# A change to a kernel

A Trainium2 kernel in Tile. Each change is traced through the code before it is run; then its result is given, and at the end why.

## The inputs

From the reference program:

~~~python
D_MODEL = 1024
BATCH = 1
SEQ = 256
DEPTH = 2
CHUNK = 64
Q_BLOCK = 128
ROPE_THETA = 10000.0
RMS_EPS = 1e-6
D_FF = 2816
DA_HEADS = 4
DA_HEAD_DIM = 64
DA_V_DIM = 2 * DA_HEAD_DIM
DA_WIDTH = DA_HEADS * DA_V_DIM
ML_HEADS = 4
ML_QK_DIM = 64
ML_V_DIM = 128
ML_WIDTH = ML_HEADS * ML_V_DIM
ML_CONV = 4
ML_QK_COLS = 2 * ML_HEADS * ML_QK_DIM
MIX_WIDTH = DA_WIDTH + ML_WIDTH
COLS = (DA_HEADS * 2 * DA_HEAD_DIM, DA_HEADS * 2 * DA_HEAD_DIM, DA_WIDTH,
        ML_QK_COLS, ML_WIDTH, ML_WIDTH, 2 * ML_HEADS)
SPLIT_IDX = tuple(int(s) for s in np.cumsum(COLS)[:-1])
IN_COLS = int(sum(COLS))
kernel_name = 'hybrid_diffattn_mlstm_macaron'
_drawn_inputs = setup_inputs
def setup_inputs(seed: int = 0) -> dict:
    key = jax.random.key(seed)
    ks = jax.random.split(key, 13)
    f32 = jnp.float32
    x = jax.random.normal(ks[0], (BATCH, SEQ, D_MODEL), f32)
    ffn_w_in = jax.random.normal(ks[1], (DEPTH, 2, D_MODEL, 2 * D_FF), f32) * D_MODEL ** -0.5
    ffn_w_out = jax.random.normal(ks[2], (DEPTH, 2, D_FF, D_MODEL), f32) * D_FF ** -0.5
    norm_gains = 1.0 + 0.05 * jax.random.normal(ks[3], (DEPTH, 6, D_MODEL), f32)
    mix_w_in = jax.random.normal(ks[4], (DEPTH, D_MODEL, IN_COLS), f32) * D_MODEL ** -0.5
    mix_w_out = jax.random.normal(ks[5], (DEPTH, MIX_WIDTH, D_MODEL), f32) * MIX_WIDTH ** -0.5
    da_lambda = 0.1 * jax.random.normal(ks[6], (DEPTH, 4, DA_HEAD_DIM), f32)
    da_subln_g = 1.0 + 0.05 * jax.random.normal(ks[7], (DEPTH, DA_V_DIM), f32)
    ml_conv_w = jax.random.normal(ks[8], (DEPTH, ML_CONV, ML_QK_COLS), f32) * ML_CONV ** -0.5
    ml_conv_b = 0.01 * jax.random.normal(ks[9], (DEPTH, ML_QK_COLS), f32)
    ml_gate_b = jnp.concatenate([
        0.1 * jax.random.normal(ks[10], (DEPTH, ML_HEADS), f32),
        jax.random.uniform(ks[11], (DEPTH, ML_HEADS), f32, minval=3.0, maxval=6.0)], axis=-1)
    ml_norm_g = 1.0 + 0.05 * jax.random.normal(ks[12], (DEPTH, ML_V_DIM), f32)
    return {'x': x, 'ffn_w_in': ffn_w_in, 'ffn_w_out': ffn_w_out, 'norm_gains': norm_gains,
            'mix_w_in': mix_w_in, 'mix_w_out': mix_w_out, 'da_lambda': da_lambda,
            'da_subln_g': da_subln_g, 'ml_conv_w': ml_conv_w, 'ml_conv_b': ml_conv_b,
            'ml_gate_b': ml_gate_b, 'ml_norm_g': ml_norm_g}
def setup_inputs(seed=0):
    import zlib
    import numpy as np
    out = dict(_drawn_inputs(seed))
    spreads = {}
    factors = {'ml_conv_b': 7.249}
    for name, (base, spread) in spreads.items():
        noise = np.random.default_rng([zlib.crc32(name.encode()), seed]).standard_normal(out[name].shape)
        drawn = base * np.exp(spread * noise) if base else spread * noise
        out[name] = __import__('jax').numpy.asarray(drawn.astype(out[name].dtype))
    for name, factor in factors.items():
        out[name] = (out[name] * factor).astype(out[name].dtype)
    return out
~~~

## The kernel

This version passes the check below. Parts that the changes do not touch are left out, as marked.

~~~python
import contextlib
import math
import numpy as np
import concourse.bass as bass
from concourse import mybir
F32 = mybir.dt.float32
F32R = mybir.dt.float32r
AF = mybir.ActivationFunctionType
ALU = mybir.AluOpType
AX = mybir.AxisListType
PSUM = bass.MemoryType.PSUM
P = 128
D = 1024
S = 256
NT = S // P
L = 2
DFF = 2816
NC_FF = DFF // 256
KT = D // P
CH = P
EPS = 1e-6
BIG = -1.0e30
DEFER = 3
AHEAD = 2
AT = (0, 2, 6, 6, 7, 22, 24, 24, 24, 24, 36, 31, 24, 38, 34, 40, 40, 52, 52, 57, 61, 60, 61, 67, 67, 69, 71, 78, 74, 74, 78, 84)
FIRST = """W5 T000 T001 A000 A001 B000 B001 W1 T002 T003 H00 L00 A002 A003 B002 B003 W1 M000 H01 L01
# ... lines 27 to 29 left out
SCRATCH = 1024
FILL = 896
CFILL = 384
PIECES_FFN = 3 * NC_FF
MIX_GROUPS = (1536, 0, 512, 2048, 1024, 2560)
PIECES_MIX = 2 * len(MIX_GROUPS) + 4
PIECES_LAYER = 2 * PIECES_FFN + PIECES_MIX
C1 = (("wg", (L, KT, 8)), ("rope", (2, NT, 64)), ("convw", (L, 4, 4)), ("convb", (L, 4)),
      ("gda", (L,)), ("gml", (L,)), ("gateb", (L, 8)))
def _lam_init(l):
    return 0.8 - 0.6 * math.exp(-0.3 * l)
def _pack(inp):
# ... lines 42 to 47 left out
    def ffn(at, l, f):
        a = w_in[l, f].reshape(2, 4, P, 2, NC_FF, 256)
        a = a.transpose(4, 0, 2, 1, 3, 5).reshape(NC_FF, 2, P, 2048)
        b = w_out[l, f].reshape(NC_FF, 2, P, D).transpose(0, 2, 1, 3).reshape(NC_FF, P, 2048)
        order = [a[0, 0], a[0, 1]]
        for c in range(1, NC_FF):
            order += [a[c, 0], a[c, 1], b[c - 1]]
        for piece in order + [b[NC_FF - 1]]:
            w[at] = piece
            at += 1
    for l in range(L):
        at = l * PIECES_LAYER
        ffn(at, l, 0)
        at += PIECES_FFN
        for n, lo in enumerate(MIX_GROUPS):
            a = m_in[l][:, lo:lo + 512].reshape(2, 4, P, 512).transpose(0, 2, 1, 3)
            w[at + 2 * n:at + 2 * n + 2] = a.reshape(2, P, 2048)
# ... lines 65 to 78 left out
    inv = (f32(10000.0) ** (-np.arange(0, 64, 2, dtype=f32) / f32(64))).astype(f32)
    ang = np.arange(S, dtype=f32)[:, None] * inv[None, :]
    cos, sin = np.cos(ang).astype(f32), np.sin(ang).astype(f32)
    rope = np.stack([np.concatenate([cos, cos], 1), np.concatenate([-sin, sin], 1)])
    s = np.arange(P)[:, None]
    j = np.arange(P)[None, :]
    mask = np.where((s // CH == j // CH) & (s <= j), 0.0, BIG).astype(f32)
    first = (np.arange(S) % CH == 0)
    scan = np.stack([np.where(first, 0.0, 1.0), np.where(first, BIG, 0.0)]).astype(f32)
    def everywhere(v):
        return np.broadcast_to(np.asarray(v).reshape(1, -1), (P, np.asarray(v).size))
# ... lines 90 to 102 left out
class _Trunk:
    def __init__(self, tc, a, out, pools):
        self.tc, self.nc, self.a, self.out = tc, tc.nc, a, out
        self.const, self.wr, self.wl, self.wh, self.tr, self.k2, self.k4, self.ded, self.hp, self.sm, self.ps = pools
        self.piece_at = 0
        self.n = 0
        self.turns = []
        self.halves = 0
        self.lend = True
    def name(self, s):
        self.n += 1
        return f"{s}_{self.n}"
    TAGS = {"kwn": ("kwn", 2), "aT0": ("aT0", 1), "aT1": ("aT1", 1)}
    for _n in ("nat", "ra", "rb", "rv", "tmp", "y", "so", "xg"):
        TAGS[_n] = ("ev", 5)
    def t2(self, nm, shape=(P, 512), dt=F32):
        tag, bufs = self.TAGS.get(nm, ("k2", 4))
        return self.k2.tile(list(shape), dt, tag=tag, bufs=bufs, name=self.name(nm))
    def t4(self, nm, shape):
        return self.k4.tile(list(shape), F32, tag="k4", name=self.name(nm))
    def small(self, nm, shape, bufs=None):
        return self.sm.tile(list(shape), F32, tag=nm, name=self.name(nm))
    def junk_tile(self, n=512):
        return self.k2.tile([P, n], mybir.dt.bfloat16, tag="junk", bufs=2, name=self.name("junk"))
    def bank(self, tag, shape=(P, 512)):
        return self.ps.tile(list(shape), F32, tag=tag, name=self.name(tag))
    def bank_pin(self, shape=(P, 512)):
        return self.ps.tile(list(shape), F32, tag="pin", bufs=2, name=self.name("pin"))
    def bank_tr(self, shape=(P, 512)):
        return self.ps.tile(list(shape), F32, tag="ptr", bufs=2, name=self.name("ptr"))
    def bank_bk(self, shape=(P, 512)):
        return self.ps.tile(list(shape), F32, tag="bk", bufs=4, name=self.name("bk"))
    def constants(self):
        t = self.const.tile([P, P + L * 3 * KT], F32, name="c_0")
        self.nc.scalar.dma_start(t, self.a["c0"])
        self.ident, self.gpre = t[:, 0:P], t[:, P:]
    def constants_mix(self):
        nc, a = self.nc, self.a
        c1 = self.const.tile([P, sum(math.prod(v) for _, v in C1)], F32, name="c_1")
        self.after(nc.sync.dma_start(c1, a["c1"]), [self.load])
        at = 0
        for name, shape in C1:
            n = math.prod(shape)
            dims = " ".join("abc"[:len(shape)])
            v = c1[:, at:at + n].rearrange(f"p ({dims}) -> p {dims}", **dict(zip("abc", shape)))
            setattr(self, name, v)
            at += n
        self.scan = self.const.tile([100, 2, S], F32, name="c_scan")
        self.after(nc.sync.dma_start(self.scan.rearrange("p a b -> p (a b)"), a["scan"]), [self.load])
        for l in range(L):
            nc.gpsimd.tensor_scalar(self.gda[:, l:l + 1], self.gda[:, l:l + 1], 1.0 - _lam_init(l), None, op0=ALU.mult)
        nc.gpsimd.tensor_scalar(self.gml, self.gml, 0.5, None, op0=ALU.mult)
        self.wgc = self.const.tile([P, L, KT, 16], F32R, name="c_wgc")
        ia = nc.scalar.activation(self.wgc[:, :, :, 0:8], self.wg, AF.Copy)
        iv = nc.vector.tensor_tensor(self.wgc[:, :, :, 8:16], self.wg, self.wgc[:, :, :, 0:8].bitcast(F32), op=ALU.subtract)
        self.fold = self.const.tile([16, 8], F32, name="c_fold")
        self.after(nc.vector.tensor_tensor(self.fold, self.ident[0:16, 0:8], self.ident[0:16, 8:16], op=ALU.add), [iv])
        mraw = self.t2("mraw", (P, P))
        self.after(nc.sync.dma_start(mraw, a["mask"]), [self.load])
        self.mask = self.const.tile([P, P], F32R, name="c_mask")
        self.identr = self.const.tile([P, P], F32R, name="c_identr")
        nc.scalar.activation(self.mask, mraw, AF.Copy)
        self.after(nc.scalar.activation(self.identr, self.ident, AF.Copy), [ia])
        lamv = self.t2("lamv", (P, L, 4, 64))
        self.after(nc.sync.dma_start(lamv.rearrange("p l a b -> p l (a b)"), a["lam"].partition_broadcast(P)), [self.load])
        prod = self.t2("lamp", (P, L, 2, 64))
        nc.vector.tensor_tensor(prod, lamv[:, :, 0::2, :], lamv[:, :, 1::2, :], op=ALU.mult)
        sums = self.const.tile([P, L, 2], F32, name="c_lams")
        nc.vector.tensor_reduce(sums, prod, axis=AX.X, op=ALU.add)
        self.lamsum = sums
        self.neglam = self.const.tile([P, L], F32, name="c_neglam")
        self.g2 = self.ded.tile([P, NT, 2, 4, 32], F32, name="g2")
        nc.gpsimd.memset(self.g2, 0.0)
        self.hot = self.const.tile([100, 4], F32, name="c_hot")
        ih = nc.vector.tensor_reduce(self.hot, self.ident[0:100].rearrange("p (a b) -> p b a", a=4)[:, 0:4, :], axis=AX.X,
                                     op=ALU.add)
        self.after(ih, [iv])
        self.ul = self.ded.tile([100, S], F32R, name="ul")
        nc.gpsimd.memset(self.ul.bitcast(F32), 0.0)
        for p in (64, 96):
            nc.gpsimd.memset(self.ul[p:p + 4].bitcast(F32), 1.0)
        self.md = self.ded.tile([100, NT, 4, P], F32R, name="md")
        nc.gpsimd.memset(self.md.bitcast(F32), 0.0)
        for t in range(NT):
            i = nc.scalar.activation(self.md[0:36, t], self.hot[0:36].unsqueeze(2).broadcast_to([36, 4, P]), AF.Copy)
            self.after(i, [ia])
        self.hotp = self.const.tile([36, 2, P], F32R, name="c_hotp")
        self.after(nc.vector.tensor_copy(self.hotp.rearrange("p a (b d) -> p (a b) d", b=2),
                                         self.hot[0:36].unsqueeze(2).broadcast_to([36, 4, 64])), [iv])
        self.qk = self.ded.tile([P, 4, S], F32, name="qk")
        self.qd = self.ded.tile([P, 2, CH], F32, name="qd")
        self.vx = self.ded.tile([P, NT, 4, P + 1], F32, name="vx")
        self.wt = self.ded.tile([P, NT, 2, 2, P], F32, name="wt")
        nc.gpsimd.memset(self.vx, 1.0)
        self.xpad = self.ded.tile([P, 4, S + 3], F32, name="xpad")
        nc.gpsimd.memset(self.xpad[:, :, 0:3], 0.0)
    def after(self, ins, others):
        for o in others:
            self.tc.add_manual_dep(ins.ins, o.ins.name, mybir.DependencyInfo(
                mybir.DependencyClass.NoSync, mybir.DependencyReason.DATA), reason="turn")
    def table(self, name, last=None):
        self.loaded = self.nc.scalar.preload_act_table_set(name)
        self.after(self.loaded, self.users + ([last] if last else []))
        self.users = []
    def func(self, *args, **kw):
        i = self.nc.scalar.activation(*args, **kw)
        self.after(i, [self.loaded])
        self.users.append(i)
        return i
    def piece(self):
        parts = self.begin_piece()
        return [parts(), parts()]
    def begin_piece(self):
        nc, i = self.nc, self.piece_at
        self.piece_at += 1
        raw = self.raw_tile(i)
        self.load = nc.sync.dma_start(raw.rearrange("p a b -> p (a b)"), self.a["w"][i])
        js = iter(range(2))
        def part():
            j = next(js)
            lo, hi = self.half_tiles(i, j)
            ia = nc.scalar.activation(hi, raw[:, j], AF.Copy)
            iv = nc.vector.tensor_tensor(lo, raw[:, j], hi.bitcast(F32), op=ALU.subtract)
            for oa, ov in self.turns.pop(0) if self.turns else ():
                self.after(ia, [oa] if oa else [])
                self.after(iv, [ov] if ov else [])
            return hi, lo
        return part
    def half_tiles(self, i, j):
        pools = (self.k4, "k4", self.k4, "k4") if self.lend and self.halves % 10 in (2, 5, 8) else (self.wl, "wl", self.wh, "wh")
        self.halves += 1
        return [pools[n].tile([P, 1024], F32R, tag=pools[n + 1], name=f"{nm}_{i}_{j}") for n, nm in ((0, "wl"), (2, "wh"))]
    def raw_tile(self, i):
        return self.wr.tile([P, 2, 1024], F32, tag="wr", name=f"wr_{i}")
    def start(self):
        nc, a = self.nc, self.a
        sp, act = nc.sync, nc.scalar
        def load_x(q, t, hf, c=slice(0, 512)):
            q.dma_start(self.x[t][:, hf * 512 + c.start:hf * 512 + c.stop], a["x"][t, hf][:, c])
        def load_w(q, i, k, n=1):
            if k == 0:
                self.early[i] = self.raw_tile(i)
            q.dma_start(self.early[i].rearrange("p a b -> p (a b)")[:, k * 512:(k + n) * 512].rearrange("p (k c) -> p k c", k=n),
                        a["w"][i].rearrange("a b -> (a b)").rearrange("(k p c) -> p k c", k=4, p=P)[:, k:k + n])
        self.constants()
        load_x(sp, 0, 0, slice(0, 256))
        load_x(sp, 0, 0, slice(256, 512))
        load_w(act, 0, 0)
        load_w(sp, 0, 1)
# ... lines 252 to 260 left out
    def first_chunk(self, pins, xT):
        nc = self.nc
        ptr, th, tl, hi, lo = {}, {}, {}, {}, {}
        def T(t, hf, k):
            if k % 2 == 0:
                bank = (self.bank_pin if hf else self.bank_bk)((P, 4, P)) if k else self.bank_tr((P, 4, P))
                for j in range(k, k + 2):
                    ptr[t, hf, j] = bank[:, j, :]
            if k == 0:
                th[t, hf] = self.tr.tile([P, 4, P], F32R, tag="th", name=self.name("th"))
                tl[t, hf] = self.tr.tile([P, 4, P], F32R, tag="tl", name=self.name("tl"))
                xT[t].append((th[t, hf], tl[t, hf]))
            at = (4 * hf + k) * P
            nc.tensor.transpose(ptr[t, hf, k], self.x[t][:, at:at + P], self.ident)
        def gain(hf, k):
            return self.gpre[:, 4 * hf + k:4 * hf + k + 1]
        def A(t, hf, k):
            nc.scalar.activation(th[t, hf][:, k], ptr[t, hf, k], AF.Copy, scale=gain(hf, k))
        def B(t, hf, k):
            nc.vector.scalar_tensor_tensor(tl[t, hf][:, k], ptr[t, hf, k], gain(hf, k), th[t, hf][:, k].bitcast(F32),
                                           op0=ALU.mult, op1=ALU.subtract)
        def raw(i, k):
            return self.early[i].rearrange("p a b -> p (a b)")[:, k * 512:(k + 1) * 512]
        def H(i, k):
            if k % 2 == 0:
                lo[i, k // 2], hi[i, k // 2] = self.half_tiles(i, k // 2)
            self.cast = nc.scalar.activation(self.cols({k // 2: (hi[i, k // 2], lo[i, k // 2])}, k)[0], raw(i, k), AF.Copy)
        def L(i, k):
            wh, wl = self.cols({k // 2: (hi[i, k // 2], lo[i, k // 2])}, k)
            self.split = nc.vector.tensor_tensor(wl, raw(i, k), wh.bitcast(F32), op=ALU.subtract)
        def M(t, i, k):
            wh, wl = self.cols({k // 2: (hi[i, k // 2], lo[i, k // 2])}, k)
            xh, xl = th[t, i][:, k], tl[t, i][:, k]
            start, stop = (i, k) == (0, 0), (i, k) == (1, 3)
            nc.tensor.matmul(pins[t], xh, wh, start=start, stop=False)
            nc.tensor.matmul(pins[t], xl, wh, start=False, stop=False)
            nc.tensor.matmul(pins[t], xh, wl, start=False, stop=stop)
        ops = dict(T=T, A=A, B=B, H=H, L=L, M=M, W=self.warm)
        for step in FIRST.split():
            ops[step[0]](*(int(c) for c in step[1:]))
    def warm(self, n):
        bank = self.bank_bk()
        for _ in range(n):
            self.nc.tensor.matmul(bank, self.zero[:, 0:P], self.zero, start=True, stop=True)
    @staticmethod
    def cols(piece, k):
        c = slice((k % 2) * 512, (k % 2) * 512 + 512)
        hi, lo = piece[k // 2]
        return hi[:, c], lo[:, c]
    def mm3(self, ps, xh, xl, wh, wl, start, stop):
        mm = self.nc.tensor.matmul
        mm(ps, xh, wh, start=start, stop=False)
        mm(ps, xh, wl, start=False, stop=False)
        mm(ps, xl, wh, start=False, stop=stop)
    def rsqrt(self, ss, width=1):
        r = self.small(f"rs{width}", (P, width))
        self.nc.gpsimd.tensor_tensor(r, ss, self.half[:, :width], op=ALU.pow)
        return r
    def prenorm(self, t, gi):
        return [self.prenorm_half(t, gi, hf) for hf in range(2)]
    def prenorm_half(self, t, gi, hf):
        nc, x = self.nc, self.x[t]
        ptr = self.bank_tr((P, 4, P))
        for k in range(4):
            nc.tensor.transpose(ptr[:, k, :], x[:, (4 * hf + k) * P:(4 * hf + k + 1) * P], self.ident)
        xg = self.t2("xg", (P, 4, P))
        th = self.tr.tile([P, 4, P], F32R, tag="th", name=self.name("th"))
        tl = self.tr.tile([P, 4, P], F32R, tag="tl", name=self.name("tl"))
# ... lines 329 to 331 left out
        iv = nc.vector.tensor_tensor(tl, xg, th.bitcast(F32), op=ALU.subtract)
        self.last = (ia, iv)
        return th, tl
    def square(self, t, hf, ss):
        return self.nc.scalar.activation(self.junk_tile(), self.x[t][:, hf * 512:hf * 512 + 512], AF.Square,
                                         scale=1.0 / 32, accum_out=ss[:, hf:hf + 1])
    def rstd(self, t):
        ss = self.small("ss", (P, 2))
        for hf in range(2):
            self.square(t, hf, ss)
        return self.rsqrt_sum(ss, EPS)
    def rsqrt_sum(self, ss, eps):
        s1 = self.small("s1", (P, 1))
        self.nc.vector.scalar_tensor_tensor(s1, ss[:, 0:1], eps, ss[:, 1:2], op0=ALU.add, op1=ALU.add)
        return self.rsqrt(s1)
    def load_gpost(self, gi):
        g = self.const.tile([P, D], F32, tag="gpost", bufs=1, name=self.name("gpost"))
        self.after(self.nc.sync.dma_start(g, self.a["gpost"][gi].partition_broadcast(P)), [self.load])
        return g
    def postnorm(self, t, po, g, half, store=False):
        nc, x = self.nc, self.x[t]
        ss = self.small("ssp", (P, 2))
        tmp = [self.t2("tmp") for _ in range(2)]
        def square(hf):
            return nc.scalar.activation(self.junk_tile(), po[hf], AF.Square, scale=1.0 / (16 if half else 32),
                                        accum_out=ss[:, hf:hf + 1])
        def scaled(hf):
            nc.vector.tensor_tensor(tmp[hf], po[hf], g[:, hf * 512:hf * 512 + 512], op=ALU.mult)
        square(0)
        scaled(0)
        ia = square(1)
        r = self.rsqrt_sum(ss, EPS * (4 if half else 1))
        scaled(1)
        for lo, n in ((0, 512), (512, 256), (768, 256)) if store else ((0, 512), (512, 512)):
            c, k = slice(lo, lo + n), slice(lo % 512, lo % 512 + n)
            iv = nc.vector.scalar_tensor_tensor(x[:, c], tmp[lo // 512][:, k], r, x[:, c], op0=ALU.mult, op1=ALU.add)
            if store:
                (nc.scalar if lo == 512 else nc.sync).dma_start(self.out[t][:, c], x[:, c])
        return ia, iv
    def run(self, phases):
        xT, r, last = [], [], []
        def enter(t, ph):
            xT.append(self.prenorm(t, ph))
            last.append(self.last)
        region = contextlib.ExitStack()
        post = []
        for ph in range(phases):
            half = ph % 3 != 1
            now = (xT, r)
            seen = 0
            self.turns = [[], [], [], [], last[:1], post] if ph else []
            for step in (self.ffn if half else self.mixer)(now, ph):
                if step == "second":
                    enter(1, ph)
                    r.append(self.rstd(1))
                    self.turns = [last[1:]] * 6
                elif step == "running":
                    region.close()
                elif step == "middle":
                    if ph == 0:
                        self.constants_mix()
                elif step == "ending":
                    region.enter_context(self.tc.manual_schedule(engines={mybir.EngineType.PE}))
                elif step == "next":
                    if ph + 1 < phases:
                        xT, r, last = [], [], []
                        enter(0, ph + 1)
                else:
                    post = [self.postnorm(seen, step[1], step[2], half, ph + 1 == phases)]
                    seen += 1
                    if seen == NT and ph + 1 < phases:
                        r.append(self.rstd(0))
        region.close()
    def ffn_hidden(self, pin, r):
        nc = self.nc
        sil = self.t2("sil", (P, 256))
        self.func(sil, pin[:, 0:256], AF.Silu, scale=r)
        h = self.t2("h", (P, 256))
        nc.vector.scalar_tensor_tensor(h, pin[:, 256:512], r, sil, op0=ALU.mult, op1=ALU.mult)
        return h
    def ffn_split(self, h):
        nc = self.nc
        ptr = self.bank_tr((P, 2, P))
        for k in range(2):
            nc.tensor.transpose(ptr[:, k, :], h[:, k * P:(k + 1) * P], self.ident)
        hh = self.hp.tile([P, 2, P], F32R, tag="hh", name=self.name("hh"))
        hl = self.hp.tile([P, 2, P], F32R, tag="hl", name=self.name("hl"))
        nc.scalar.activation(hh, ptr, AF.Copy)
        nc.vector.tensor_tensor(hl, ptr, hh.bitcast(F32), op=ALU.subtract)
        return hh, hl
    def ffn_evac(self, pin, r):
        return self.ffn_split(self.ffn_hidden(pin, r))
    def ffn(self, pre, gi_post):
        xT, r = pre
        def in_piece(t, kh, pin, w):
            xh, xl = xT[t][kh]
            for k in range(4):
                self.mm3(pin, xh[:, k, :], xl[:, k, :], *self.cols(w, k),
                         start=kh == 0 and k == 0, stop=kh == 1 and k == 3)
        def out_part(c, t, h, wo):
            hh, hl = h[t]
            for hf in range(2):
                for k in range(2):
                    self.mm3(po[t][hf], hh[:, k, :], hl[:, k, :], *self.cols(wo, 2 * k + hf),
                             start=c == 0 and k == 0, stop=c == NC_FF - 1 and k == 1)
        po, pend = None, []
        if not xT:
            xT += [[], []]
            pins = [self.bank_bk() for _ in range(NT)]
            self.piece_at = 2
            with self.tc.manual_schedule(engines={mybir.EngineType.PE, mybir.EngineType.Activation, mybir.EngineType.DVE}):
                self.first_chunk(pins, xT)
            self.turns = [[(self.cast, self.split)]]
            for t in range(NT):
                ss = self.small("ss", (P, 2))
                for hf in range(2):
                    self.after(self.square(t, hf, ss), [self.cast])
                r.append(self.rsqrt_sum(ss, EPS))
            h = [self.ffn_evac(pins[t], r[t]) for t in range(NT)]
            begin = 1
        else:
            w0 = [self.piece(), self.piece()]
            w1 = [self.piece()]
            pa, pa1 = self.bank_pin(), self.bank_pin()
            in_piece(0, 0, pa, w0[0])
            in_piece(0, 1, pa, w0[1])
            ha = self.ffn_hidden(pa, r[0])
            yield "second"
            in_piece(0, 0, pa1, w1[0])
            ha = self.ffn_split(ha)
            pb = self.bank_pin()
            in_piece(1, 0, pb, w0[0])
            in_piece(1, 1, pb, w0[1])
            yield "running"
            w1.append(self.piece())
            in_piece(0, 1, pa1, w1[1])
            hb = self.ffn_evac(pb, r[1])
            pend = [(0, [ha, hb], self.piece())]
            pb1 = self.bank_pin()
            ha1 = self.ffn_evac(pa1, r[0])
            in_piece(1, 0, pb1, w1[0])
            in_piece(1, 1, pb1, w1[1])
            po = [[self.bank_bk() for _ in range(2)] for _ in range(NT)]
            for t in range(NT):
                out_part(0, t, *pend[0][1:])
            pend = []
            h = [ha1, self.ffn_evac(pb1, r[1])]
            begin = 2
        for c in range(begin, NC_FF):
            ws = [self.piece(), self.piece()]
            pend.append((c - 1, h, self.piece()))
            if c == 3:
                g = self.load_gpost(gi_post)
                yield "middle"
            pins = [self.bank_pin() for _ in range(NT)]
            for kh in range(2):
                for t in range(NT):
                    in_piece(t, kh, pins[t], ws[kh])
            if c == NC_FF - 1:
                break
            h = [self.ffn_evac(pins[t], r[t]) for t in range(NT)]
            if len(pend) == DEFER - 1 or po is None:
                if po is None:
                    po = [[self.bank_bk() for _ in range(2)] for _ in range(NT)]
                cc, hc, wo = pend.pop(0)
                for t in range(NT):
                    out_part(cc, t, hc, wo)
        yield "ending"
        h = [self.ffn_evac(pins[0], r[0]), None]
        pend.append((c, h, self.piece()))
        out_part(pend[0][0], 0, *pend[0][1:])
        h[1] = self.ffn_evac(pins[1], r[1])
        for p in pend[1:]:
            out_part(p[0], 0, *p[1:])
        yield "done", po[0], g
        for p in pend[:-1]:
            out_part(p[0], 1, *p[1:])
        yield "next"
        out_part(pend[-1][0], 1, *pend[-1][1:])
        yield "done", po[1], g
    def mixer(self, pre, gi_post):
        m = _Mixer(self, pre, gi_post // 3)
        ws = [self.piece(), self.piece()]
        self.lend = False
        ws1 = [self.piece()]
        pins, pins1 = [self.bank_pin()], [self.bank_pin()]
        m.part(0, 0, pins[0], ws[0])
        m.part(0, 1, pins[0], ws[1])
        m.gate_part(0)
        m.conv_input(0, pins[0])
        yield "second"
        m.part(0, 0, pins1[0], ws1[0])
        m.conv_input_t(0)
        pins.append(self.bank_pin())
        ws1.append(self.piece())
        m.gate_part(1)
        gpost = []
        m.traverse(self, pins[1], ws, pins1, ws1, lambda: gpost.append(self.load_gpost(gi_post)))
        gpost = gpost[0]
        self.lend = True
        ws = [self.piece() for _ in range(4)]
        po = [[self.bank_bk() for _ in range(2)] for _ in range(NT)]
        def outp(t, part, hf):
            for k in range(4):
                yh, yl = m.yT[t][part]
                self.mm3(po[t][hf], yh[:, k, :], yl[:, k, :], *self.cols(ws[2 * part + k // 2], 2 * (k % 2) + hf),
                         start=part == 0 and k == 0, stop=part == 1 and k == 3)
        outp(0, 0, 0)
        m.outputs_ml(0)
        outp(0, 0, 1)
        outp(0, 1, 0)
        m.outputs_ml(1)
        outp(0, 1, 1)
        yield "done", po[0], gpost
        outp(1, 0, 0)
        outp(1, 0, 1)
        yield "next"
        outp(1, 1, 0)
        outp(1, 1, 1)
        yield "done", po[1], gpost
    def lambdas(self):
        nc = self.nc
        self.func(self.lamsum, self.lamsum, AF.Exp)
        for i in range(L):
            n = self.neglam[:, i:i + 1]
            nc.vector.tensor_tensor(n, self.lamsum[:, i, 1:2], self.lamsum[:, i, 0:1], op=ALU.subtract)
            nc.vector.tensor_scalar(n, n, -_lam_init(i), None, op0=ALU.add)
class _Mixer:
    def __init__(self, tr, pre, l):
        self.tr, self.l = tr, l
        self.xT, self.r = pre
        self.yT = [[None, None] for _ in range(NT)]
        self.conved = None
        self.rot, self.qkT, self.so, self.p = [], [], [], {}
        self.aT, self.lsum, self.hn, self.y = [None] * NT, [None] * NT, [None] * NT, [None] * NT
        nc = tr.nc
        self.T, self.mm, self.act = nc.tensor.transpose, nc.tensor.matmul, nc.scalar.activation
        self.stt, self.tt = nc.vector.scalar_tensor_tensor, nc.vector.tensor_tensor
        self.ts = nc.vector.tensor_scalar
    def traverse(self, tr, pin, ws, pins1, ws1, load_gpost):
        steps = [(lambda k=k: self.part_step(1, k // 4, k % 4, pin, ws[k // 4])) for k in range(8)]
        late = {8: [lambda: self.conv_input(1, pin)]}
        def group(evac, pieces, pins, order=((0, 0), (0, 1), (1, 0), (1, 1))):
            for kh, t in order:
                for k in range(4):
                    steps.append(lambda t=t, kh=kh, k=k: self.part_step(t, kh, k, pins(t), pieces[kh]))
                if kh == 1:
                    late.setdefault(len(steps), []).append(lambda t=t: evac(pins(t), t))
        def new_bank():
            banks = {}
            def get(t):
                if t not in banks:
                    banks[t] = tr.bank_pin()
                return banks[t]
            return get
        b1 = {0: pins1[0]}
        def pin1(t):
            if t not in b1:
                b1[t] = tr.bank_pin()
            return b1[t]
        group(self.rope, ws1, pin1, order=((1, 0), (0, 1), (1, 1)))
        casts = []
        for evac in (self.rope, self.values_ml, self.values_da, self.output_gate):
            at = len(steps)
            pieces = [[None, None], [None, None]]
            for kh in range(2):
                begin = []
                for j in range(2):
                    def cast(kh=kh, j=j, pieces=pieces, begin=begin):
                        if not begin:
                            begin.append(tr.begin_piece())
                        pieces[kh][j] = begin[0]()
                    casts.append((at + 8 * kh + 2 * j, cast))
            group(evac, pieces, new_bank())
        stages = {}
        for at, stage in self.stages():
            stages.setdefault(at, []).append(stage)
        stages.setdefault(50, []).append(load_gpost)
        for s in range(len(steps) + 1):
            while casts and casts[0][0] <= s + AHEAD:
                casts.pop(0)[1]()
            for f in late.get(s, []) + stages.get(s, []):
# ... lines 614 to 616 left out
    def stages(self):
        return zip(AT, (
            self.gate_copy,
            self.gate_inputs,
# ... lines 621 to 651 left out
    def part(self, t, kh, pin, w):
        for k in range(4):
            self.part_step(t, kh, k, pin, w)
    def part_step(self, t, kh, k, pin, w):
        xh, xl = self.xT[t][kh]
        self.tr.mm3(pin, xh[:, k, :], xl[:, k, :], *self.tr.cols(w, k), start=kh == 0 and k == 0, stop=kh == 1 and k == 3)
    def transposed(self, a, tag="ptr"):
        ptr = self.tr.bank_tr((P, 4, P)) if tag == "ptr" else self.tr.bank_bk((P, 4, P))
        for b in range(4):
            self.T(ptr[:, b, :], a[:, b * P:(b + 1) * P], self.tr.ident)
        return ptr
    def hilo(self, ptr, gain):
        th = self.tr.tr.tile([P, 4, P], F32R, tag="th", name=self.tr.name("yh"))
        tl = self.tr.tr.tile([P, 4, P], F32R, tag="tl", name=self.tr.name("yl"))
        self.act(th, ptr, AF.Copy, scale=gain)
        self.stt(tl, ptr, gain, th.bitcast(F32), op0=ALU.mult, op1=ALU.subtract)
        return th, tl
    def conv_input(self, t, pin):
        tr = self.tr
        if t == 0:
            self.xpad = tr.xpad
        nat = tr.t2("nat")
        with tr.tc.high_priority():
            self.act(nat, pin, AF.Copy, scale=self.r[t])
        self.nat = nat
    def conv_input_t(self, t):
        self.act(self.xpad[:, :, 3 + t * P:3 + (t + 1) * P], self.transposed(self.nat), AF.Copy)
    def conv(self, blocks):
        tr, l = self.tr, self.l
        if self.conved is None:
            self.conved = tr.t4("conv", (P, 4, S))
        conv = self.conved
        for b in blocks:
            self.act(conv[:, b, :], self.xpad[:, b, 0:S], AF.Identity, scale=tr.convw[:, l, b, 0:1],
                     bias=tr.convb[:, l, b:b + 1])
            for j in range(1, 4):
                self.stt(conv[:, b, :], self.xpad[:, b, j:j + S], tr.convw[:, l, b, j:j + 1], conv[:, b, :],
                         op0=ALU.mult, op1=ALU.add)
    def conv_silu(self):
        tr, conv = self.tr, self.conved
        tr.func(tr.qk, conv, AF.Silu)
        self.q, self.kT = tr.qk[:, 0:2, :], tr.qk[:, 2:4, :]
        tr.table("exp_and_others")
    def gate_part(self, t):
        tr, l, mm = self.tr, self.l, self.mm
        if t == 0:
            self.pgt = tr.bank_bk((16, NT, P))
        for kt in range(KT):
            xh, xl = (v[:, kt % 4, :] for v in self.xT[t][kt // 4])
            mm(self.pgt[:, t, :], tr.wgc[:, l, kt, :], xh, start=kt == 0, stop=False)
            mm(self.pgt[:, t, :], tr.wgc[:, l, kt, :], xl, start=False, stop=kt == KT - 1)
    def gate_copy(self):
        self.gT = self.tr.t2("gT", (16, NT, P))
        self.tr.table("natural_log_exp_and_others", self.act(self.gT, self.pgt, AF.Copy))
    def gate_inputs(self):
        tr, l, gT = self.tr, self.l, self.gT
        pg = tr.bank_bk((P, NT, 8))
        self.gn = tr.small("gn", (P, NT, 8))
        for t in range(NT):
            self.mm(pg[:, t, :], gT[:, t, :], tr.fold, start=True, stop=True)
        for t in range(NT):
            self.stt(self.gn[:, t, :], pg[:, t, :], self.r[t], tr.gateb[:, l, :], op0=ALU.mult, op1=ALU.add)
        for t in range(NT):
            tr.nc.gpsimd.tensor_copy(tr.g2[:, t, 0, :, 0:4], self.gn[:, t, 0:4].unsqueeze(1).broadcast_to([P, 4, 4]))
    def gate_logs(self):
        tr, gn = self.tr, self.gn
        lg = self.lg = tr.small("lg", (P, NT, 4))
        self.stt(lg, gn[:, :, 4:8], -1.0, gn[:, :, 4:8], op0=ALU.mult, op1=ALU.min)
        tr.func(lg, lg, AF.Exp)
        tr.func(lg, lg, AF.Ln, bias=1.0)
        if self.l == 0:
            tr.lambdas()
    def gate_log_f(self):
        for t in range(NT):
            self.stt(self.tr.g2[:, t, 1, :, 0:4], self.gn[:, t, 4:8].unsqueeze(1).broadcast_to([P, 4, 4]), 0.0,
                     self.lg[:, t].unsqueeze(1).broadcast_to([P, 4, 4]), op0=ALU.min, op1=ALU.subtract)
    def gate_rows(self):
        tr, T, g2 = self.tr, self.T, self.tr.g2
        ptg = self.ptg = tr.bank_bk((100, 2, S))
        for i in (1, 0):
            for t in range(NT):
                T(ptg[:, i, t * P:(t + 1) * P], g2[:, t, i].rearrange("p a b -> p (a b)")[:, 0:100], tr.ident)
# ... lines 734 to 755 left out
    def gate_exps(self, t):
        tr = self.tr
        cols = slice(t * P, t * P + P)
        pe = tr.bank_bk()
        self.mm(pe, tr.ul[:, cols], tr.md[:, t].rearrange("p h j -> p (h j)"), start=True, stop=False)
        self.mm(pe, tr.identr, tr.mask.unsqueeze(1).broadcast_to([P, 4, P]), start=False, stop=True)
        eE = tr.t2("eE")
        tr.func(eE, pe, AF.Exp)
        self.eE.append(eE)
    def gate_decays(self):
        tr, tt = self.tr, self.tt
        bc, u, M = (v[0:36] for v in (self.bc, self.u, self.M))
        ex = self.ex = tr.t4("ex", (36, 2, S))
        tt(ex[:, 0, 0:CH], u[:, 0:CH], M[:, CH - 1:CH].broadcast_to([36, CH]), op=ALU.subtract)
        tt(ex[:, 0, CH:S], self.mp[0:36, 1:2].broadcast_to([36, CH]), M[:, CH:S], op=ALU.subtract)
        self.stt(ex[:, 1, :], bc, -1.0, M, op0=ALU.mult, op1=ALU.subtract)
        tr.func(ex, ex, AF.Exp)
        tr.table("silu_and_others")
        eh = self.eh = tr.t2("eh", (36, CH), F32R)
        self.act(eh, ex[:, 0, CH:S], AF.Copy)
        tt(eh[32:36], ex[32:36, 0, CH:S], eh[32:36].bitcast(F32), op=ALU.subtract)
    def weighted_qk(self):
        tr, nc = self.tr, self.tr.nc
        pdb = tr.bank_bk((P, 2, CH))
        for pr in range(2):
            self.mm(pdb[:, pr, :], tr.hotp[:, pr, :], self.eh, start=True, stop=True)
        ptn = tr.bank_bk((P, 1 + NT, 4))
        for n, row in enumerate((self.ex[0:4, 0, 0:P], self.ex[0:4, 1, 0:P], self.ex[0:4, 1, P:S])):
            self.T(ptn[:, n, :], row, tr.ident[0:4, 0:4])
        self.wem = tr.small("wem", (P, 1 + NT, 4))
# ... lines 786 to 793 left out
    def intra_weights(self):
        tr, mm = self.tr, self.mm
        pss = [tr.bank_bk((P, NT, 2, P)) for _ in range(2)]
        for t in range(NT):
            cols = slice(t * P, t * P + P)
            for pr in range(2):
                for hh in range(2):
                    rows = slice(hh * 64, hh * 64 + 64)
                    mm(pss[hh][:, t, pr, :], self.kT[rows, pr, cols], self.q[rows, pr, cols], start=True, stop=True)
        for t in range(NT):
            for hh in range(2):
                eE = self.eE[t].rearrange("p (a b j) -> p a b j", a=2, b=2)
                self.stt(tr.wt[:, t, :, hh, :], pss[hh][:, t], 0.125, eE[:, :, hh, :], op0=ALU.mult, op1=ALU.mult)
    def rope(self, pin, t):
        tr, tt = self.tr, self.tt
        v, a, b = tr.t2("rv"), tr.t2("ra"), tr.t2("rb")
        v8, a8, b8 = (i.rearrange("p (g d) -> p g d", g=8) for i in (v, a, b))
        with tr.tc.high_priority():
            self.act(v, pin, AF.Copy, scale=self.r[t])
            tt(a8, v8, tr.rope[:, 0, t, :].unsqueeze(1).broadcast_to([P, 8, 64]), op=ALU.mult)
            for lo, hi in ((0, 32), (32, 0)):
                sn = tr.rope[:, 1, t, lo:lo + 32].unsqueeze(1).broadcast_to([P, 8, 32])
                tt(b8[:, :, lo:lo + 32], v8[:, :, hi:hi + 32], sn, op=ALU.mult)
            tt(a, a, b, op=ALU.add)
        self.rot.append(a)
    def roped(self, i, t, scale):
        if t == 0:
            self.qkT.append(self.tr.t4("qkT", (P, 4, S)))
        self.act(self.qkT[i][:, :, t * P:(t + 1) * P], self.transposed(self.rot[2 * i + t]), AF.Copy, scale=scale)
    def values_da(self, pin, t):
        if t == 0:
            self.vd = self.tr.t4("vd", (P, NT, 512))
        with self.tr.tc.high_priority():
            self.act(self.vd[:, t, :], pin, AF.Copy, scale=self.r[t])
    def scores(self, t, h0):
        tr, nc = self.tr, self.tr.nc
        nk, nh = P * (t + 1), 4 // (t + 1)
        if h0 == 0:
            self.aT[t] = tr.t2(f"aT{t}", (P, t + 1, 4, P))
            self.mx = tr.small("mx", (P, 2, 4))
            self.lsum[t] = tr.small("lsum", (P, 2, 4))
        hs = slice(h0, h0 + nh)
        pcs = [tr.bank_bk((P, nh, nk)) for _ in range(2)]
        for h in range(nh):
            for c in range(2):
                rows = slice(c * 64, c * 64 + 64)
                self.mm(pcs[c][:, h, :], self.qkT[0][rows, h0 + h, t * P:(t + 1) * P],
                        self.qkT[1][rows, h0 + h, 0:nk], start=True, stop=True)
        for c in range(2):
            nc.vector.memset(pcs[c][0:64, :, nk - 64:nk], BIG)
            nc.vector.tensor_reduce(self.mx[:, c, hs], pcs[c], axis=AX.X, op=ALU.max, negate=True)
        if t:
            p = [tr.t2("p", (P, 2, nk)) for _ in range(nh)]
# ... lines 847 to 856 left out
    def combine(self, t, h0):
        tr, nc, l = self.tr, self.tr.nc, self.l
        nk, nh = P * (t + 1), 4 // (t + 1)
        hs = slice(h0, h0 + nh)
        lsum, aT = self.lsum[t], self.aT[t]
        c1 = tr.small("c1", (P, nh))
# ... lines 863 to 871 left out
    def attend(self, t):
        tr, l = self.tr, self.l
        po = tr.bank_bk((P, 4, P))
        for h in range(4):
            for kt in range(t + 1):
                self.mm(po[:, h, :], self.aT[t][:, kt, h, :], self.vd[:, kt, h * P:(h + 1) * P],
                        start=kt == 0, stop=kt == t)
        ss = tr.small("ssa", (P, 4))
        for h in range(4):
            self.act(tr.junk_tile(P), po[:, h, :], AF.Square, scale=2.0 ** -3.5, accum_out=ss[:, h:h + 1])
        l2 = tr.small("l2", (P, 4))
        self.tt(l2, self.lsum[t][:, 0, :], self.lsum[t][:, 0, :], op=ALU.mult)
        self.stt(ss, l2, EPS, ss, op0=ALU.mult, op1=ALU.add)
        sc = tr.rsqrt(ss, 4)
        y = tr.t2("y", (P, 4, P))
        self.tt(y, po, sc.unsqueeze(2).broadcast_to([P, 4, P]), op=ALU.mult)
        self.y[t] = y
    def attended(self, t):
        y = self.transposed(self.y[t].rearrange("p h e -> p (h e)"))
        self.yT[t][0] = self.hilo(y, self.tr.gda[:, self.l:self.l + 1])
    def values_ml(self, pin, t):
        with self.tr.tc.high_priority():
            self.act(self.tr.vx[:, t, :, 0:P], pin.rearrange("p (h e) -> p h e", h=4),
                                            AF.Copy, scale=self.r[t])
    def state(self):
        tr = self.tr
        pd = tr.bank_bk((P, 2, P + 1))
        for pr in range(2):
            for hh in range(2):
                self.mm(pd[hh * 64:hh * 64 + 64, pr, :], self.kwn[:, 2 * pr + hh, :], tr.vx[:, 0, 2 * pr + hh, :],
                        start=True, stop=True)
        self.C = tr.small("C", (P, 2, P + 1))
        tr.nc.vector.tensor_copy(self.C, pd)
    def numerators(self, t):
        tr, mm = self.tr, self.mm
        num = [tr.bank_bk((P, 2, P + 1)) for _ in range(2)]
        for pr in range(2):
            for hh in range(2):
                mm(num[hh][:, pr, :], tr.wt[:, t, pr, hh, :], tr.vx[:, t, 2 * pr + hh, :],
                   start=pr == 0, stop=t == 0, skip_group_check=True)
        if t:
            for pr in range(2):
                for hh in range(2):
                    rows = slice(hh * 64, hh * 64 + 64)
                    mm(num[hh][:, pr, :], tr.qd[rows, pr, :], self.C[rows, pr, :], start=False, stop=True,
                       skip_group_check=True)
        return num
    def output_gate(self, pin, t):
        tr = self.tr
        rh = tr.small("rhalf", (P, 1))
        self.ts(rh, self.r[t], 0.5, None, op0=ALU.mult)
        so = tr.t2("so", (P, 4, P))
        with tr.tc.high_priority():
            tr.func(so.rearrange("p h e -> p (h e)"), pin, AF.Tanh, scale=rh)
        self.stt(so, so, 1.0, self.hn[t], op0=ALU.add, op1=ALU.mult)
        self.so.append(so)
    def normed_ml(self, t):
        tr, act, tt = self.tr, self.act, self.tt
        num = self.numerators(t)
        ss = tr.small("ssm", (P, 4))
        dm = tr.small("dm", (P, 4))
        for h in range(4):
            act(tr.junk_tile(P), num[h % 2][:, h // 2, 0:P], AF.Square, scale=2.0 ** -3.5, accum_out=ss[:, h:h + 1])
        for hh in range(2):
            act(dm[:, hh::2], num[hh][:, :, P], AF.Abs)
        tt(dm, dm, self.wem[:, 1 + t, :], op=ALU.max)
        tt(dm, dm, dm, op=ALU.mult)
        self.stt(ss, dm, EPS, ss, op0=ALU.mult, op1=ALU.add)
        self.ts(ss, ss, 1e-37, 1e37, op0=ALU.max, op1=ALU.min)
        sc = tr.rsqrt(ss, 4)
        y = tr.t2("hn", (P, 4, P))
        for hh in range(2):
            tt(y[:, hh::2, :], num[hh][:, :, 0:P], sc[:, hh::2].unsqueeze(2).broadcast_to([P, 2, P]), op=ALU.mult)
        self.hn[t] = y
    def outputs_ml(self, t):
        y = self.transposed(self.so[t].rearrange("p h e -> p (h e)"))
        self.yT[t][1] = self.hilo(y, self.tr.gml[:, self.l:self.l + 1])
def _trunk(tc, a, out, phases=3 * L):
    nc = tc.nc
    with contextlib.ExitStack() as st:
        def pool(name, bufs, **kw):
            return st.enter_context(tc.tile_pool(name=name, bufs=bufs, **kw))
        fill = pool("fill", 1)
        fill.tile([P, FILL // 4], F32, name="fill")
        wr, wl, wh, trp, k4 = pool("wr", 3), pool("wl", 7), pool("wh", 7), pool("tr", 6), pool("k4", 6)
        hp, k2, const, ded = pool("hp", 4), pool("k2", 10), pool("const", 1), pool("ded", 1)
        const.tile([P, CFILL // 4], F32, name="cfill")
        pools = (const, wr, wl, wh, trp, k2, k4, ded, hp, pool("sm", 2), pool("ps", 1, space=PSUM))
        tr = _Trunk(tc, a, out, pools)
        tr.x = [tr.const.tile([P, D], F32, name=f"x{t}") for t in range(NT)]
        tr.early = {}
        tr.start()
        tr.users = []
        tr.table("silu_and_others")
        tr.half = tr.const.tile([P, 16], F32, name="c_half")
        nc.gpsimd.memset(tr.half, -0.5)
        tr.run(phases)
def kernel(**inputs):
    import concourse.bacc as bacc
    import concourse.tile as tile
    from concourse.bass_utils import run_bass_kernel_spmd
    nc = bacc.Bacc("TRN2", target_bir_lowering=False, num_devices=1, dynamic_dma_scratch_size=SCRATCH)
    arrays, aps = {}, {}
    for name, v in _pack(inputs).items():
        arrays[f"in_{name}_dram"] = v
        aps[name] = nc.dram_tensor(f"in_{name}_dram", v.shape, mybir.dt.from_np(v.dtype), kind="ExternalInput").ap()
    out = nc.dram_tensor("out_0_dram", (NT, P, D), F32, kind="ExternalOutput").ap()
    with tile.TileContext(nc, schedule_with_timeline_sim=True) as tc:
        _trunk(tc, aps, out)
    res = run_bass_kernel_spmd(nc, [arrays], core_ids=[0])
    return res.results[0]["out_0_dram"].reshape(1, S, D)
~~~

## The check

Each version is built for the chip and then run in the instruction-level simulator with its race detector on. The run must end, and the outputs must be finite and agree with the reference within bounds. A version can fail by a data race, a semaphore race, a deadlock, NaN or inf, wrong values, a read of memory that it has not written, or a refusal by the build. The simulator fills memory that was never written with NaN and refuses most reads of bytes that still belong to an earlier tile. Tile gives a tile its slot at its first write; tiles of one tag take their slots in the order in which the code first writes them, while other ready work may be reordered; a deadlock over slots is found when the kernel is built.

## Change 1, to the kernel above

~~~diff
--- before.py
+++ after.py
@@ -434,6 +434,17 @@
                 for k in range(2):
                     self.mm3(po[t][hf], hh[:, k, :], hl[:, k, :], *self.cols(wo, 2 * k + hf),
                              start=c == 0 and k == 0, stop=c == NC_FF - 1 and k == 1)
+        def out_rows(c, h, wo):
+            for k in range(2):
+                for n in range(3):
+                    for b in range(4):
+                        for half, (t, hf) in ((0, divmod(b, 2)), (1, divmod(b ^ 2, 2))):
+                            rows = slice(half * 64, half * 64 + 64)
+                            xs, ws = h[t], self.cols(wo, 2 * k + hf)
+                            lhs, rhs = ((0, 0), (0, 1), (1, 0))[n]
+                            self.nc.tensor.matmul(po[t][hf], xs[lhs][rows, k, :], ws[rhs][rows],
+                                                  start=c == 0 and k == 0 and n == 0 and half == t, stop=False,
+                                                  skip_group_check=True)
         po, pend = None, []
         if not xT:
             xT += [[], []]
@@ -472,8 +483,7 @@
             in_piece(1, 0, pb1, w1[0])
             in_piece(1, 1, pb1, w1[1])
             po = [[self.bank_bk() for _ in range(2)] for _ in range(NT)]
-            for t in range(NT):
-                out_part(0, t, *pend[0][1:])
+            out_rows(0, *pend[0][1:])
             pend = []
             h = [ha1, self.ffn_evac(pb1, r[1])]
             begin = 2
@@ -494,8 +504,7 @@
                 if po is None:
                     po = [[self.bank_bk() for _ in range(2)] for _ in range(NT)]
                 cc, hc, wo = pend.pop(0)
-                for t in range(NT):
-                    out_part(cc, t, hc, wo)
+                out_rows(cc, hc, wo)
         yield "ending"
         h = [self.ffn_evac(pins[0], r[0]), None]
         pend.append((c, h, self.piece()))
~~~

### Trace

1. The diff, hunk by hunk.
- Hunk 1 adds `out_rows(c, h, wo)`: 2×3×4×2 = 48 matmuls per chunk. Each contracts over 64 partitions (`rows` 0:64 or 64:128) of `hh`/`hl` (pool `hp`, [128, 2, 128], F32R) and of `wo` halves (tags `wl`, `wh`, `k4`). Each writes all 128 partitions × 512 fp32 of one of four banks `po[t][hf]` (tag `bk`, bufs 4).
- Hunk 2 replaces the two `out_part(0, t, ...)` calls in the later phases with `out_rows(0, ...)`.
- Hunk 3 replaces the `out_part(cc, t, ...)` calls in the chunk loop with `out_rows(cc, ...)`.
- No tile, tag, DMA or semaphore is added. The ending still uses `out_part`.

2. Issue order for one (k, n). The bank index is 2t+hf, so half 0 writes bank b and half 1 writes bank b^2.
- b=0: rows 0:64 → po[0][0]; rows 64:128 → po[1][0].
- b=1: rows 0:64 → po[0][1]; rows 64:128 → po[1][1].
- b=2: rows 0:64 → po[1][0]; rows 64:128 → po[0][0].
- b=3: rows 0:64 → po[1][1]; rows 64:128 → po[0][1].
Naming row tile A for 0:64 and B for 64:128, the stream is A0 B2 A1 B3 A2 B0 A3 B1, and then the next (k, n) opens with A0 B2 again.

3. Is every term summed once? Each bank gets A and B once per (k, n), so the 128-deep contraction is the sum of two 64-deep ones. `xs = h[t]` is (hh, hl), and `cols` returns (hi, lo). The pairs (0,0), (0,1), (1,0) give hh·wh, hh·wl and hl·wh, the three products of `mm3`. `self.cols(wo, 2 * k + hf)` selects half k, columns hf·512, which is row block k of `w_out` and output half hf. The count per bank is 2×3×2 = 12 half-depth matmuls, equal to 6 full ones. The arithmetic closes.

4. Does `start` fall on the first write of each bank? The condition is `c == 0 and k == 0 and n == 0 and half == t`.
- Bank 0 (t=0): first write A0, half 0, start set.
- Bank 2 (t=1): first write B2, half 1, start set.
- Bank 1 (t=0): first write A1, start set.
- Bank 3 (t=1): first write B3, start set.
- A2, A3 have half 0 with t=1, and B0, B1 have half 1 with t=0, so start is clear and they add.
The Trainium skill, "PSUM — Partial Sum Buffer", states that a first matmul clears the written-bits over the bank on the quadrants it writes; here that is all four quadrants and all 512 columns. It also states that matmuls start and complete in program order. In program order each bank is overwritten once and then accumulated.

5. Which chunks go which way? `NC_FF` = 2816 // 256 = 11 and `DEFER - 1` = 2.
- Phase 0, `begin = 1`: at c=1, pend = [0] and `po is None`, so `out_rows(0)` runs. At c=2, pend = [1] with length 1, so nothing. At c=3, pend = [1, 2], pop 1. At c=9, pop 7. At c=10, pend = [8, 9] and the loop breaks.
- Later phases: `out_rows(0)` in hunk 2, then c=2 holds [1], c=3 pops 1, and c=9 pops 7.
- The ending runs `out_part` for 8, 9 and 10 on both t, with `stop=c == NC_FF - 1 and k == 1`.
Chunks 0–7 use `out_rows`, with `stop=False` as before for those chunks. The stop flag still comes at chunk 10, and all eleven chunks land.

6. Are the operands legal? Both `xs[lhs][rows, k, :]` ([64, 128]) and `ws[rhs][rows]` ([64, 512]) start at the same partition, 0 or 64. The Trainium skill, "TensorE: Matmul & The Clock Gate", requires the tile row to match the operands' start partition at 0/32/64/96 and the column to match the output's start, 0 here. The output is one 2 KiB bank. Both operands are F32R in SBUF. The ending's `mm3` calls carry no `skip_group_check`; each bank had a start matmul at c=0 and no stop since. Whether the group check records a skipped matmul, the Trainium skill does not say.

7. Who writes the bytes read? `ffn_split` writes `hh` and `hl` whole through `activation(hh, ptr, AF.Copy)` and `tensor_tensor(hl, ...)`. `part()` writes `hi` and `lo` whole. Both run before `out_rows` in code order, so no unwritten read arises.

8. Slots. `out_rows` needs h[0] and h[1] together from its second matmul and frees both at its end. Tag `hh` has 4 slots. At c=3 the evacuation of chunk 3 is written before `out_rows(1)`, when chunks 1 and 2 hold 2×2 = 4 slots; so the write of `hh` for chunk 3 needs a slot that `out_rows(1)` frees. Its four transposes need only `ptr` (bufs 2) and `h` (tag `k2`, 4 slots): both `ptr` tiles fit, so TensorE reaches `out_rows(1)`, which depends on chunk 1 and `wo` only. Both slots then free. In hunk 2, ha, hb and ha1 hold 3 slots. For `bk`, po[1][0] is now first written second; in phase 0 all four slots come from `pins` and earlier banks whose readers precede in code. No cycle appears.

9. The new hazard: can row tiles A and B write one bank at once? Before the change every matmul into `po` used all 128 rows, one tile. Now po[1][0] gets B2 at position 2 and A2 at position 5; po[0][0] gets A0 at 1 and B0 at 6; po[0][1] gets A1 at 3, B1 at 8, and A1 again at 11. All cover the same four quadrants and columns.
The PSUM page named in step 4 says different row tiles cannot use one bank at the same time, that software must synchronise them, and that two such writes into one bank × quadrant raised the collision error. Program order of start and end does not exclude overlap, since matmuls on distinct row groups run concurrently.

10. What separates B2 from A2? Only A1 and B3 stand between them. A2 follows A1 on the same row tile, A1 follows A0, and B2 starts beside A0. By timing B2 has probably ended when A2 starts, which is the purpose of `b ^ 2`. That is spacing and not a wait: Tile gives two TensorE instructions queue order only, and no semaphore, drain or separate PSUM tile per row tile is in the printed lines. `intra_weights` and `scores` keep each row tile in its own bank (`pss[hh]`, `pcs[c]`), whereas here both must sum into the same bank. No line closes the pair. Whether an intervening matmul on the same row tile counts as ordering, the Trainium skill does not say.

11. Weighing. Sums, start flags, operands and slots close in steps 3–8. The open item is the unsynchronised pair of row-tile writes into one bank, present on every schedule from `out_rows(0)` of phase 0, first at B2 against A2 in po[1][0]. A refusal at build, for this pair or the group check, is possible but rests on nothing printed. A pass is possible if the two-matmul spacing is accepted as order. The forecast is a PSUM bank conflict reported as a data race.

Verdict before the run: it fails with a data race (chance of passing: 36 in 100).

### Result

The version failed with a data race.

~~~text
PsumBankConflict: PSUM bank conflict (core 0): PE WRITE(bk_57_410) and the earlier PE WRITE(bk_57_410) both use PSUM bank 3, partitions 0-31, and nothing orders them: the earlier instruction is PE instruction #134 and engine PE is only synchronized with PE instructions through #118. PSUM collision: two Tensor Engine matmuls from different row tiles (stationary operands at SBUF partitions 64 and 0, tiling mode 64x128) write the same PSUM bank quadrant (partitions 0-127 and 0-127) without ordering. The PE array runs different row tiles of one tiling mode concurrently; on trn2 this is NRT error 1004 (PSUM_COLLISION) at 4 or more fp32 columns per matmul and silently wrong sums at 1-2 columns.
Prior Instruction I-413 :  PE Matmult out=[dt.float32@bk_57_410_set:[[512, 128], [1, 512]]] in=[dt.float32r@wh_4_0_329_set+65536:[[1024, 64], [1, 512]], dt.float32r@hh_41_302_set+16384:[[256, 64], [1, 128]]] start_tensor_calc=True stop_tensor_calc=False tile_size=(64, 128) tile_position=(64, 0) 
Current Instruction I-416 :  PE Matmult out=[dt.float32@bk_57_410_set:[[512, 128], [1, 512]]] in=[dt.float32r@wh_4_0_329_set:[[1024, 64], [1, 512]], dt.float32r@hh_41_302_set:[[256, 64], [1, 128]]] start_tensor_calc=False stop_tensor_calc=False tile_size=(64, 128) tile_position=(0, 0) 
~~~

## Trying a fix

Steps 9 and 10 found it: I-413 is B2 and I-416 is A2, both into `po[1][0]` (`bk_57_410`, bank 3), with PE known only through #118. Eight single-tile banks do not fit beside `pin` and `ptr`, so each tile switch within a bank needs a completed wait.

~~~diff
--- before.py
+++ after.py
@@ -436,14 +436,20 @@
                              start=c == 0 and k == 0, stop=c == NC_FF - 1 and k == 1)
         def out_rows(c, h, wo):
-            for k in range(2):
-                for n in range(3):
+            for turn in range(2):
+                if turn:
+                    seen = self.junk_tile(4)
                     for b in range(4):
-                        for half, (t, hf) in ((0, divmod(b, 2)), (1, divmod(b ^ 2, 2))):
-                            rows = slice(half * 64, half * 64 + 64)
-                            xs, ws = h[t], self.cols(wo, 2 * k + hf)
-                            lhs, rhs = ((0, 0), (0, 1), (1, 0))[n]
-                            self.nc.tensor.matmul(po[t][hf], xs[lhs][rows, k, :], ws[rhs][rows],
-                                                  start=c == 0 and k == 0 and n == 0 and half == t, stop=False,
-                                                  skip_group_check=True)
+                        self.nc.vector.tensor_copy(seen[:, b:b + 1], po[b // 2][b % 2][:, 0:1])
+                for k in range(2):
+                    for n in range(3):
+                        for hf in range(2):
+                            for half in range(2):
+                                t = half ^ turn ^ (c % 2)
+                                rows = slice(half * 64, half * 64 + 64)
+                                xs, ws = h[t], self.cols(wo, 2 * k + hf)
+                                lhs, rhs = ((0, 0), (0, 1), (1, 0))[n]
+                                self.nc.tensor.matmul(po[t][hf], xs[lhs][rows, k, :], ws[rhs][rows],
+                                                      start=c == 0 and turn == 0 and k == 0 and n == 0, stop=False,
+                                                      skip_group_check=True)
         po, pend = None, []
         if not xT:
~~~

Each bank takes six matmuls of one row tile, then a VectorE read, then six of the other; the read waits for the first six and the next write waits for it. The factor `c % 2` keeps the row tile unchanged across chunks. No slot is added, and `junk` keeps its size. The open risks are a refusal to read an unstopped group, and the ending's unskipped group check. `numerators` already mixes full and half row tiles in one bank, which weighs towards a pass. Chance of passing: 70 in 100.

The patched version stopped with an error in the simulator.

~~~text
RuntimeError: I-1803: start=False matmul into bk_55_408 outside an open accumulation group in that PSUM bank (none started, already stopped, or the data belongs to another group): missing start=True?
~~~

### A second try, on top of the first

The run shows the first fault gone: no bank conflict is reported before I-1803, and another fault that it hid now shows. I-1803 adds with `start=False` into `bk_55_408`, a `bk` bank with no open group. The bank opened by `out_rows(0)` is written with `skip_group_check=True`, so likely no group was recorded, and the ending's `out_part` calls through `mm3` then add to it unskipped. Step 6 left this point open. `out_rows` needs no skip: each bank has one start, over all its columns, and its stop comes in chunk 10. The repair drops the skip there and leaves the ending checked. A VectorE read inside a now recorded group might be refused, so the wait between the turns moves to a `pin` tile: matmul, VectorE read, matmul, with the turns tied around them by `after`.

~~~diff
--- before.py
+++ after.py
@@ -436,9 +436,12 @@
                              start=c == 0 and k == 0, stop=c == NC_FF - 1 and k == 1)
         def out_rows(c, h, wo):
+            done, gate = [], []
             for turn in range(2):
                 if turn:
-                    seen = self.junk_tile(4)
-                    for b in range(4):
-                        self.nc.vector.tensor_copy(seen[:, b:b + 1], po[b // 2][b % 2][:, 0:1])
+                    bank = self.bank_pin((P, P))
+                    mark = self.nc.tensor.matmul(bank, self.ident, self.ident, start=True, stop=True)
+                    self.after(mark, done)
+                    self.nc.vector.tensor_copy(self.junk_tile(P), bank)
+                    gate = [self.nc.tensor.matmul(bank, self.ident, self.ident, start=True, stop=True)]
                 for k in range(2):
                     for n in range(3):
@@ -449,7 +452,9 @@
                                 xs, ws = h[t], self.cols(wo, 2 * k + hf)
                                 lhs, rhs = ((0, 0), (0, 1), (1, 0))[n]
-                                self.nc.tensor.matmul(po[t][hf], xs[lhs][rows, k, :], ws[rhs][rows],
-                                                      start=c == 0 and turn == 0 and k == 0 and n == 0, stop=False,
-                                                      skip_group_check=True)
+                                i = self.nc.tensor.matmul(po[t][hf], xs[lhs][rows, k, :], ws[rhs][rows],
+                                                          start=c == 0 and turn == 0 and k == 0 and n == 0, stop=False)
+                                self.after(i, gate)
+                                if not turn:
+                                    done.append(i)
         po, pend = None, []
         if not xT:
~~~

The second `pin` matmul waits for the VectorE read, which waits for the first, placed behind all 24 matmuls of turn 0; turn 1 follows it, so every row-tile switch is ordered. Each bank's group now opens at its start and closes in chunk 10. New risks are the extra `pin` tile per chunk in a tag of two slots, whose earlier holders need only `ffn_hidden`, the `after` edges on TensorE, and a group check that dislikes half-depth tiles. None looks likely. Chance of passing: 74 in 100.

The patched version passed the check.

The patched version passed, and it was not run on a chip. The patch cures the race: each row-tile switch in a `po` bank waits. Against the second fault it drops only the skip: the `start` and `stop` flags of the `out_rows` matmuls are those of the first try, so this part changes what the check sees and not the sums. It gives up overlap across the turns, and since `gate` holds all four banks, it orders more than the bank-by-bank switches need. Dropping the skip and moving the wait to `pin` ran together, so neither is proven alone. The first try's run shows no refusal of its VectorE reads before I-1803, but there the writes skipped the check.

## Why change 1 failed

The rule is in the message and in the Trainium skill, "PSUM — Partial Sum Buffer": different row tiles may not use one bank at once, and software must synchronise them. The older `intra_weights` and `scores` were protected by one bank per row tile (`pss[hh]`, `pcs[c]`), and the `po` sums by full-depth matmuls.

The second fault has its own rule: a checked matmul with `start=False` needs an accumulation group that the check sees as open in that bank. The skipped starts of `out_rows` likely opened none, which the unskipped `mm3` calls of the ending met.

On a chip an overlap gives error 1004 at 512 columns, by the skill page; whether the spacing of two matmuls avoids the overlap is not run.

The trace in hindsight. Steps 9 and 10 decided the case and hold: two matmuls between B2 and A2 are spacing and not a wait. The first result shows that the spacing is not accepted as order, and that the build refused the kernel neither for this pair nor over slots, as step 8 argued. That run stopped before the ending, so the group check of step 6 stayed open. The first try reached it in the simulator: a start at c=0 and no later stop were not enough while `out_rows` skipped the check. The patched version, with the skip dropped, passed it. Step 10's "By timing B2 has probably ended" was a guess and is not run. Step 8's claim on the earlier `bk` banks rested partly on the left-out `FIRST` lines.

To carry over. When a change makes matmuls of different row tiles of one tiling mode write the same PSUM bank and quadrant, whether into one sum or into disjoint columns, find for each bank the point where the row tile changes and look for a completion wait or an explicit drain there. Queue order on TensorE and a few matmuls in between do not order the two writes. Check also that a checked matmul with `start=False` does not rely on a start that skipped the group check, which may have recorded no group.
